# A change to a kernel

A Trainium2 kernel in raw Bass. Each change is traced through the code before it is run; then its result is given, and at the end why.

## The inputs

From the reference program:

~~~python
D_MODEL = 2048
BATCH = 1
SEQ = 256
DEPTH = 1
HEAD_DIM = 64
N_HEADS_SWA = 16
N_KV_SWA = 2
N_HEADS_FOX = 16
WINDOW = 128
BLOCK = 128
D_FF = 5632
CONV_WIDTH = 3
EPS = 1e-6
D_SWA = N_HEADS_SWA * HEAD_DIM
D_KV_SWA = N_KV_SWA * HEAD_DIM
D_FOX = N_HEADS_FOX * HEAD_DIM
D_MIX = D_SWA + D_FOX
D_IN = D_SWA + 2 * D_KV_SWA + 3 * D_FOX + N_HEADS_FOX
MIX_WIDTH = D_MODEL
HEAD_DIM_2 = 128
SB_HEADS = 8
SB_WIDTH = SB_HEADS * HEAD_DIM_2
SB_BLOCK = 128
GLA_HEADS = 4
GLA_HEAD_V = HEAD_DIM_2
GLA_HEAD_K = HEAD_DIM_2 // 2
GLA_WIDTH = GLA_HEADS * GLA_HEAD_V
GLA_KEY_WIDTH = GLA_HEADS * GLA_HEAD_K
GLA_GATE_RANK = 16
GLA_GATE_TAU = 16.0
GLA_CHUNK = 64
SGU_GROUPS = 4
SGU_WIDTH = MIX_WIDTH - SB_WIDTH - GLA_WIDTH
SGU_GROUP_DIM = SGU_WIDTH // SGU_GROUPS
SGU_CHUNK = 128
N_MIX_HEADS = MIX_WIDTH // HEAD_DIM_2
N_MEM = 256
XA_HEADS = 4
XA_HEAD_DIM = 128
XA_WIDTH = XA_HEADS * XA_HEAD_DIM
IN_WIDTH = sum(IN_SPLITS)
_drawn_inputs = setup_inputs
def setup_inputs(seed=0):
    out = dict(first_inputs(seed))
    for name, value in second_inputs(seed + 1).items():
        if name != "x":
            out[name + "_2"] = value
    return out
def setup_inputs(seed=0):
    import zlib
    import numpy as np
    out = dict(_drawn_inputs(seed))
    spreads = {}
    factors = {'conv_b': 3.208,
     'norm_mix_2': 5.144,
     'b_gla_gate_2': 7.893,
     'sgu_norm_2': 8.0,
     'b_sgu_2': 6.186,
     'out_norm_2': 8.0,
     'norm_xattn_2': 8.0,
     'norm_mem_2': 8.0,
     'final_norm_2': 2.76}
    for name, (base, spread) in spreads.items():
        noise = np.random.default_rng([zlib.crc32(name.encode()), seed]).standard_normal(out[name].shape)
        drawn = base * np.exp(spread * noise) if base else spread * noise
        out[name] = __import__('jax').numpy.asarray(drawn.astype(out[name].dtype))
    for name, factor in factors.items():
        out[name] = (out[name] * factor).astype(out[name].dtype)
    return out
~~~

## The kernel

This version passes the check below. Parts that the changes do not touch are left out, as marked.

~~~python
from contextlib import ExitStack
import concourse.bass as bass
from concourse import mybir
F32 = mybir.dt.float32
F32R = mybir.dt.float32r
BF16 = mybir.dt.bfloat16
I32 = mybir.dt.int32
ALU = mybir.AluOpType
ACT = mybir.ActivationFunctionType
AX = mybir.AxisListType.X
P = 128
S = 256
# ... lines 13 to 21 left out
D_FF = 5632
FFT = D_FF // P
# ... lines 24 to 34 left out
W = 512
PIECE = 1024
SLOTS = 4
PLAN = (
    [("kv_a", 4), ("q_a", 8), ("q_a", 8), ("v_b", 8), ("v_b", 8), ("q_b", 8), ("k_b", 8), ("q_b", 8), ("k_b", 8)]
    + [("w_out", 8)] * 4 + [("w_up", 8)] * 22 + [("w_down", 24)] * 4
    + [("gla_qk", 8), ("gla_v", 8)] + [("sb_q", 8)] * 2 + [("sb_k", 8)] * 2 + [("sb_v", 8)] * 2
    + [("gla_g", 8), ("sgu_u", 8), ("sgu_v", 8), ("sgu_g", 8)] + [("sb_g", 8)] * 2
    + [("xk", 8), ("xv", 8)] + [("w_out2", 8)] * 4 + [("xq", 8)] + [("xo", 2)] * 4
)
FIRST_PIECE = [sum(n for _, n in PLAN[:g]) for g in range(len(PLAN) + 1)]
GROUP = {}
for _g, (_name, _n) in enumerate(PLAN):
# ... lines 48 to 53 stand in the diff
GAIN_ROWS = BSGU_AT + SGU_GROUPS
PHASES = ["pre_mix", "grp", "pre_ffn", "norm_mix_2", "norm_mem_2", "out_norm_2", "norm_xattn_2"]
READER = [GROUP[n][0] for n in ("kv_a", "w_out", "w_up", "gla_qk", "xk", "w_out2", "xq")]
# ... lines 57 to 59 left out
def build(nc, A, out):
    with ExitStack() as ctx:
        def sem(name):
            return ctx.enter_context(nc.semaphore(name))
        def region(specs):
            with ExitStack() as scope:
                return [scope.enter_context(nc.sbuf_tensor(n, shape, dt)) for n, shape, dt in specs]
        def keep(name, shape, dt=F32):
# ... lines 68 to 86 stand in the diff
        (work, mix_gain, qaT, kaT, ka2, va, qbT, kbT, vb, eye2, eye_f, distm, foxm, probs, probsT, biased, sink, sink8,
         bf, fz, fm, fa, lf2, c8, cT2, gain_rows, conv_rows, junk, junk_d) = region([
             ("work", [P, NB, D], F32), ("mix_gain", [P, D], F32), ("qaT", [P, 8, S], F32), ("kaT", [P, S], F32),
# ... lines 90 to 94 left out
             ("cT2", [P, S], F32R), ("gain_rows", [GAIN_ROWS, P], F32), ("conv_rows", [2 * FFT, 4, P], F32),
             ("junk", [P, 2048], BF16), ("junk_d", [P, 2048], BF16)])
        g_hi, g_lo, cv_gate, cv_val, coef = region([
            ("g_hi", [P, FFT, S], F32R), ("g_lo", [P, FFT, S], F32R), ("cv_gate", [P, 4, S], F32),
            ("cv_val", [P, 4, S], F32), ("coef", [P, 2, 4, 4], F32)])
        with ExitStack() as scope:
# ... lines 101 to 103 left out
            with ExitStack() as inner:
                def part(name, shape, dt=F32):
                    return inner.enter_context(nc.sbuf_tensor(name, shape, dt))
                gqk = part("gqk", [P, 2, 2, S])
                gvv = part("gvv", [P, NB, 512])
                la = part("la", [P, NB, S])
                bT = part("bT", [P, 2, S])
# ... lines 111 to 131 left out
            sb_one = loc("sb_one", [P, P])
            tri_neg = loc("tri_neg", [P, P])
            ones_neg = loc("ones_neg", [P, P])
            with ExitStack() as inner:
# ... lines 136 to 143 stand in the diff
                inter = part("inter", [P, 512])
                prod = part("prod", [P, 512])
                levels = part("levels", [P, 8, P])
            with ExitStack() as inner:
                def part(name, shape, dt=F32):
                    return inner.enter_context(nc.sbuf_tensor(name, shape, dt))
                z_s = part("z_s", [P, 2, 384])
                z_m = part("z_m", [P, 2, 384])
                z_e = part("z_e", [P, 2, 384])
                z_p = part("z_p", [P, 2, 384])
                z_a = part("z_a", [P, 2, 384])
            with ExitStack() as inner:
                def part(name, shape, dt=F32):
                    return inner.enter_context(nc.sbuf_tensor(name, shape, dt))
                out_gain = part("out_gain", [P, D])
                junk2 = part("junk2", [P, 2048], BF16)
                junk2_d = part("junk2_d", [P, 2048], BF16)
        bank = [ctx.enter_context(nc.psum_tensor(f"bank{i}", [P, 512], F32)) for i in range(4)]
        upper = ctx.enter_context(nc.psum_tensor("upper", [P, 4, 512], F32))
        bank += [upper[:, i, :] for i in range(4)]
        raw_loaded = [sem(f"raw_loaded{i}") for i in range(SLOTS)]
        hi_ready, lo_ready, mm_done = sem("hi_ready"), sem("lo_ready"), sem("mm_done")
        banks_free = sem("banks_free")
        x_loaded = [sem("x_loaded0"), sem("x_loaded1")]
        rows_loaded, consts_loaded = sem("rows_loaded"), sem("consts_loaded")
        conv_loaded, conv_T, conv_ready = sem("conv_loaded"), sem("conv_T"), sem("conv_ready")
        fr_loaded, fr_split_hi, fr_split_lo, fr_done = sem("fr_loaded"), sem("fr_split_hi"), sem("fr_split_lo"), sem("fr_done")
        ident_ready, pool_ready, dve_ready = sem("ident_ready"), sem("pool_ready"), sem("dve_ready")
        rows_T, tables_ready, first_row = sem("rows_T"), sem("tables_ready"), sem("first_row")
        va_T, va_ready, lf_T, lf_ready, lf_cleared = [sem(n) for n in ("va_T", "va_ready", "lf_T", "lf_ready", "lf_cleared")]
        squares, mean_ready, root_ready, rstd_ready, scaled = (
            sem("squares"), sem("mean_ready"), sem("root_ready"), sem("rstd_ready"), sem("scaled"))
        squares_d, scaled_act, idle_ready = sem("squares_d"), sem("scaled_act"), sem("idle_ready")
        tr_done, hiT_done, loT_done = sem("tr_done"), sem("hiT_done"), sem("loT_done")
        k_copied, k_cleared = sem("k_copied"), sem("k_cleared")
        f_z, f_abs, f_exp, f_ln, f_min, f_log, f_cum, f_c = [sem("f_" + n) for n in ("z", "abs", "exp", "ln", "min", "log", "cum", "c")]
        scores_done, biased_done, row_max, neg_max, exp_done, den_done, recip_done, probs_T, probsT_copied, pv_done, out_done = [
            sem(n) for n in ("scores_done", "biased_done", "row_max", "neg_max", "exp_done", "den_done", "recip_done",
                             "probs_T", "probsT_copied", "pv_done", "out_done")]
        gain_loaded, y_scaled, x_added = sem("gain_loaded"), sem("y_scaled"), sem("x_added")
        sq_first, mul_first, sums_ready = sem("sq_first"), sem("mul_first"), sem("sums_ready")
        coef_ready, conv_tap2, conv_tap1, gelu_done, glu_done, g_hi_done, g_lo_done = [
            sem(n) for n in ("coef_ready", "conv_tap2", "conv_tap1", "gelu_done", "glu_done", "g_hi_done", "g_lo_done")]
        second_loaded, second_pool, second_dve = sem("second_loaded"), sem("second_pool"), sem("second_dve")
        r_copied, gate_logits, ga_abs, ga_exp, ga_ln, ga_log, cum_done, b_ready = [
            sem(n) for n in ("r_copied", "gate_logits", "ga_abs", "ga_exp", "ga_ln", "ga_log", "cum_done", "b_ready")]
        cleared, rel_ready, decayed, qk_decayed, level_scores, level_added, gla_out, gla_copied = [
            sem(n) for n in ("cleared", "rel_ready", "decayed", "qk_decayed", "level_scores", "level_added", "gla_out", "gla_copied")]
        z_done, zs_done, zabs_done, zexp_done, zln_done, zmask_done, zmax_done, sp_done, spm_done, inc_done, t_done, a_done, so_done, so_copied = [
            sem(n) for n in ("z_done", "zs_done", "zabs_done", "zexp_done", "zln_done", "zmask_done", "zmax_done", "sp_done",
                             "spm_done", "inc_done", "t_done", "a_done", "so_done", "so_copied")]
        sgu_sq, sgu_mean, sgu_root, sgu_rstd, sgu_vn, sguT_done, sguT_ready, sgu_mixed, sgu_done = [
            sem(n) for n in ("sgu_sq", "sgu_mean", "sgu_root", "sgu_rstd", "sgu_vn", "sguT_done", "sguT_ready", "sgu_mixed", "sgu_done")]
        mem_loaded, hsq_done, hsum_done, hmean, hroot, hrstd, hscaled, hgated = [
            sem(n) for n in ("mem_loaded", "hsq_done", "hsum_done", "hmean", "hroot", "hrstd", "hscaled", "hgated")]
        xs_done, xmax_done, xneg_done, xexp_done, xrecip_done, xnorm_done, xpT_done, xpT_copied, xo_done, xo_hi, xo_lo = [
            sem(n) for n in ("xs_done", "xmax_done", "xneg_done", "xexp_done", "xrecip_done", "xnorm_done", "xpT_done",
                             "xpT_copied", "xo_done", "xo_hi", "xo_lo")]
        out_scaled0, out_scaled, stored, x_gained = sem("out_scaled0"), sem("out_scaled"), sem("stored"), sem("x_gained")
        def st(k, n=2):
# ... lines 204 to 211 stand in the diff
            return 2 * (g + 1) + off
        def piece_size(u):
            g = max(i for i in range(len(PLAN)) if FIRST_PIECE[i] <= u)
            return P * 4 if PLAN[g][0] == "w_down" and u - FIRST_PIECE[g] >= 20 else PIECE
        block = ctx.enter_context(nc.Block())
        @block.sync
        def _(sp):
            def load(src, row, kcs, col, w, u, i=None, step=0):
                s = u % SLOTS
                if u >= SLOTS:
                    sp.wait_ge(lo_ready, u - SLOTS + 1 + (0 if i is None else i * step))
                rows = src[row:row + kcs * P]
                cols = rows[:, col:col + w] if i is None or isinstance(col, int) else rows[:, bass.ds(col, w)]
                sp.dma_start(wide(raw, s, kcs, w), cols.rearrange("(k p) n -> p k n", p=P)).then_inc(raw_loaded[s], 16)
            def group(src, col, g, i=None, step=0, pieces=(2,) * 8, w=W):
                row = 0
                for j, kcs in enumerate(pieces):
                    load(src, row, kcs, col, w, FIRST_PIECE[g] + j, i, step)
                    row += kcs * P
            w_in = A["w_in"][0]
            xr = A["x"][0].rearrange("(b p) d -> b p d", p=P)
# ... lines 233 to 236 left out
            def gain(name, lo, n, src):
                r = GAIN_AT[name] + lo
                sp.dma_start(gain_rows[r:r + n, :], src[0].rearrange("(k p) -> k p", p=P)).then_inc(rows_loaded, 16)
            gain("grp", 0, 8, A["grp_swa_g"])
            gain("grp", 8, 8, A["grp_fox_g"])
            gain("pre_ffn", 0, 16, A["pre_ffn_g"])
            gain("norm_mix_2", 0, 16, A["norm_mix_2"])
            gain("out_norm_2", 0, 16, A["out_norm_2"])
            gain("norm_mem_2", 0, 16, A["norm_mem_2"])
            gain("norm_xattn_2", 0, 16, A["norm_xattn_2"])
            sp.dma_start(gain_rows[BSGU_AT:BSGU_AT + SGU_GROUPS, :], A["b_sgu_2"][0]).then_inc(rows_loaded, 16)
            for g, col in enumerate([QA, QA + W, VB, VB + W, QB, KB, QB + W, KB + W], 1):
                group(w_in, col, g)
            with sp.Fori(0, 2) as i:
                for e in range(2):
                    group(A["w_out"][0], i * (2 * W) + e * W, GROUP["w_out"][e], i, 16)
            with sp.Fori(0, 11) as i:
                for e in range(2):
                    group(A["w_up"][0], i * W + e * D_FF, GROUP["w_up"][e], i, 16)
            with sp.Fori(0, 2) as i:
                for e in range(2):
                    group(A["w_down"][0], i * (2 * W) + e * W, GROUP["w_down"][e], i, 48, pieces=DOWN)
            w_in2 = A["w_in_2"][0]
            sp.wait_ge(fr_split_lo, 1)
            sp.dma_start(fr_raw[:, :, :], w_in2[:, GLR:GLR + 16].rearrange("(k p) n -> p k n", p=P)).then_inc(fr_loaded, 16)
            group(w_in2, GLQ, GROUP["gla_qk"][0])
# ... lines 263 to 276 left out
            with sp.Fori(0, 2) as i:
                for e in range(2):
                    group(A["w_out_2"][0], i * (2 * W) + e * W, GROUP["w_out2"][e], i, 16)
            group(A["w_xq_2"][0], 0, GROUP["xq"][0])
            for e in range(4):
                group(A["w_xo_2"][0], e * W, GROUP["xo"][e], pieces=(2, 2))
# ... lines 283 to 290 left out
        def _(pool):
# ... lines 292 to 304 left out
            pool.dma_start(conv_rows[:, 0:3, :], A["conv_w"][0].rearrange("c (t p) -> t c p", p=P)).then_inc(conv_loaded, 16)
            pool.dma_start(conv_rows[:, 3, :], A["conv_b"][0].rearrange("(t p) -> t p", p=P)).then_inc(conv_loaded, 16)
            pool.dma_start(sink[:, :], A["sinks"][0].partition_broadcast(P)).then_inc(consts_loaded, 16)
            pool.dma_start(bf[:, :], A["b_forget"][0].rearrange("(h a) -> h a", a=1)).then_inc(consts_loaded, 16)
# ... lines 309 to 326 left out
                for half in range(2):
                    pool.dma_start(ka2[half * HD:(half + 1) * HD, kv, half, :], kaT[kv * HD:(kv + 1) * HD, :]).then_inc(k_copied, 16)
            pool.dma_start(mix_gain[:, :], A["post_mix_g"][0].partition_broadcast(P)).then_inc(gain_loaded, 16)
# ... lines 330 to 337 stand in the diff
            pool.iota(xor_t[:, :], [[1, P]], base=0, channel_multiplier=0).then_inc(second_pool, 1)
            pool.memset(sb_neg[:, :], 0.0).then_inc(second_pool, 1)
            pool.memset(sb_one[:, :], 1.0).then_inc(second_pool, 1)
            pool.memset(tri_neg[:, :], -1.0).then_inc(second_pool, 1)
            pool.memset(ones_neg[:, :], -1.0).then_inc(second_pool, 1)
# ... lines 343 to 350 left out
            pool.dma_start(out_gain[:, :], A["final_norm_2"].partition_broadcast(P)).then_inc(gain_loaded, 16)
        @block.scalar
        def _(act):
            def split(u, i=None, step=0, n=None):
                if u >= TOTAL:
                    return
                s = u % SLOTS
                n = n or piece_size(u)
# ... lines 359 to 365 stand in the diff
                    split(u + j + SLOTS - 1, i, step)
                    if side and j:
                        side(j - 1)
                if side and not take:
                    side(n - 1)
                act.wait_ge(mm_done, FIRST_PIECE[g + 1] + (0 if i is None else i * step))
                if take:
                    take()
                if side and take:
                    side(n - 1)
            def out_of(g, b):
                return bank[2 * (g % 2) + b][:, :]
            def copy_out(dst, g, b=0, func=ACT.Copy):
                act.activation(dst, out_of(g, b), func).then_inc(banks_free, 1)
            def warm(k, func):
                act.wait_ge(dve_ready, 1)
                act.activation(stat[:, 240 + k:241 + k], ones[:, 0:1], func)
            def phase(n, side=None):
                at = GAIN_AT[PHASES[n]]
                if n == 0:
                    act.wait_ge(tables_ready, 1)
                for c in range(KC):
                    if side and c % 4 == 0 and c // 4 < SLOTS - 1:
# ... lines 389 to 391 left out
                    ins = act.activation(hT_hi[:, c, :], bank[pair_bank(n, c // 2)][:, c % 2 * S:(c % 2 + 1) * S], ACT.Copy,
                                         scale=gains[:, at + c:at + c + 1])
                    if c % 2:
                        ins.then_inc(hiT_done, 1)
            def scale_part(dst, src, n, factor):
                act.wait_ge(rstd_ready, n)
                for b in range(NB):
                    act.activation(dst[:, b, 3 * W:D], src[:, b, 3 * W:D], ACT.Copy, scale=factor(b, 3)).then_inc(scaled_act, 1)
            n_squares = [0]
            def square(src, col, done, jk):
                if done is squares:
# ... lines 403 to 409 left out
            act.dma_start(gain_rows[0:KC, :], A["pre_mix_g"][0].rearrange("(k p) -> k p", p=P)).then_inc(first_row, 16)
# ... lines 411 to 419 left out
            act.activation(fr_hi[:, :, :], fr_raw[:, :, :], ACT.Copy).then_inc(fr_split_hi, 1)
            def probs_copy(i):
# ... lines 422 to 424 left out
                act.activation(probsT[:, i % 2, :], bank[6][:, 0:384], ACT.Copy).then_inc(probsT_copied, 1)
# ... lines 426 to 461 left out
            act.activation(kaT[:, :], bank[0][:, 0:S], ACT.Copy).then_inc(banks_free, 1)
# ... lines 463 to 474 left out
            def k_halves(g, pair):
                act.wait_ge(k_cleared, 2)
                act.activation(kbT[0:HD, pair:pair + 2, 0, :], out_of(g, 0)[0:HD, :].rearrange("p (a b) -> p a b", a=2), ACT.Copy)
                act.activation(kbT[HD:P, pair:pair + 2, 1, :], out_of(g, 0)[HD:P, :].rearrange("p (a b) -> p a b", a=2),
                               ACT.Copy).then_inc(banks_free, 1)
# ... lines 480 to 488 left out
            def squares_out(g, i, jk, n):
                m = i * 2 + n % 4
                act.activation(jk[:, 0:W], out_of(g, 0), ACT.Square, accum_out=part_sq[:, 0, bass.ds(m, 1)]).then_inc(sq_first, 1)
                act.wait_ge(mul_first, n + 1 + i * 2)
                act.activation(jk[:, W:2 * W], out_of(g, 1), ACT.Square, accum_out=part_sq[:, 1, bass.ds(m, 1)]).then_inc(banks_free, 1)
# ... lines 494 to 511 left out
            def taps(e, i):
                g = GROUP["w_up"][e]
# ... lines 514 to 519 left out
            def glu_hi(i):
                act.wait_ge(glu_done, i + 1)
                act.activation(g_hi[:, bass.ds(i * 4, 4), :], cv_val[:, :, :], ACT.Copy).then_inc(g_hi_done, 1)
            def up(i, last=None):
                group(GROUP["w_up"][0], i, 16, side=lambda j: glu_hi(last) if j == 2 and last is not None else None)
                taps(0, i)
                def gelu(j):
                    if j == 1:
                        act.wait_ge(banks_free, evacuated(GROUP["w_up"][0]) + i * 4)
                        act.activation(cv_gate[:, :, :], cv_gate[:, :, :], ACT.Gelu_apprx_tanh).then_inc(gelu_done, 1)
                group(GROUP["w_up"][1], i, 16, side=gelu)
                act.wait_ge(g_lo_done, i) if last is not None else None
                taps(1, i)
            up(0)
            with act.Fori(1, 11) as i:
# ... lines 535 to 537 left out
            for i in range(2):
                for e in range(2):
                    g = GROUP["w_down"][e]
# ... lines 541 to 549 left out
            act.activation(fr_hi[:, :, :], fr_raw[:, :, :], ACT.Copy).then_inc(fr_split_hi, 1)
            phase(3)
            g = GROUP["gla_qk"][0]
            group(g)
            act.activation(gqk[:, 0, :, :].rearrange("p a b -> p (a b)"), out_of(g, 0), ACT.Copy, scale=HD ** -0.5).then_inc(banks_free, 1)
            g = GROUP["gla_v"][0]
            act.wait_ge(fr_done, 2)
            act.activation(rT[:, :], bank[4][0:16, 0:S], ACT.Copy).then_inc(r_copied, 1)
            group(g)
            copy_out(gvv[:, 0, :], g)
            def gate_logs():
                act.wait_ge(gate_logits, 1)
                act.activation(la[:, :, :].rearrange("p a b -> p (a b)"), bank[5][:, :], ACT.Abs).then_inc(ga_abs, 1)
                act.wait_ge(ga_abs, 1)
# ... lines 564 to 566 left out
            def decay_sums():
                act.wait_ge(cum_done, 1)
                act.activation(bT[:, :, :].rearrange("p a b -> p (a b)"), bank[6][:, :], ACT.Copy, scale=1.0 / GATE_TAU).then_inc(b_ready, 1)
# ... lines 570 to 578 left out
            def gla_side(n):
# ... lines 580 to 585 left out
                if n == 22:
                    act.wait_ge(gla_out, 2)
                    act.activation(mix2[:, 0, 1024:1536], bank[6][:, :], ACT.Copy).then_inc(gla_copied, 1)
            dsts = [(sbq, 0), (sbq, 4), (sbk, 0), (sbk, 4)]
            for n in range(6):
                g = GROUP["sb_q"][0] + n
# ... lines 592 to 594 left out
                else:
                    copy_out(sbv[:, 0, W * (n - 4):W * (n - 3)], g)
            def stick(i):
                if i < SB_HEADS:
# ... lines 599 to 603 left out
                    act.activation(z_s[:, s, :], bank[4][:, 0:384], ACT.Copy, scale=WIDE_SCALE).then_inc(zs_done, 1)
# ... lines 605 to 668 left out
            g = GROUP["xq"][0]
            group(g, take=lambda: copy_out(mix2[:, 0, 0:W], g))
# ... lines 671 to 676 left out
            def x_probs(h):
# ... lines 678 to 680 left out
                act.activation(x_pT[:, h % 2, :], bank[4 + h][:, :], ACT.Copy).then_inc(xpT_copied, 1)
            def x_out_hi(h):
                act.wait_ge(xo_done, h + 1)
                act.activation(hT_hi[:, h, :], bank[4 + h][:, 0:S], ACT.Copy).then_inc(xo_hi, 1)
# ... lines 685 to 697 left out
            for e in range(4):
                g = GROUP["xo"][e]
                group(g)
                for b in range(NB):
                    act.wait_ge(banks_free, evacuated(g) - 1 + b)
                    act.activation(junk2[:, b * W:(b + 1) * W], x_tok[:, b, e * W:(e + 1) * W], ACT.Square,
# ... lines 704 to 708 left out
            for c in range(2):
                act.activation(mem_tok[:, 0, c * D // 2:(c + 1) * D // 2], x_tok[:, 0, c * D // 2:(c + 1) * D // 2], ACT.Copy,
                               scale=st(16)[:, 0:1]).then_inc(out_scaled0, 1)
        @block.vector
        def _(dve):
            def split(u, i=None, step=0, n=None):
                if u >= TOTAL:
                    return
# ... lines 717 to 723 stand in the diff
                    split(u + j + SLOTS - 1, i, step)
                    if side and j:
                        side(j - 1)
                if side and not take:
                    side(n - 1)
                dve.wait_ge(mm_done, FIRST_PIECE[g + 1] + (0 if i is None else i * step))
                if take:
                    take()
                if side and take:
                    side(n - 1)
# ... lines 734 to 737 left out
            def phase(n, side=None):
                at = GAIN_AT[PHASES[n]]
                for c in range(KC):
                    if side and c % 4 == 0 and c // 4 < SLOTS - 1:
# ... lines 742 to 744 left out
                    dve.scalar_tensor_tensor(out=hT_lo[:, c, :], in0=bank[pair_bank(n, c // 2)][:, c % 2 * S:(c % 2 + 1) * S],
                                             scalar=gains[:, at + c:at + c + 1], in1=hT_hi[:, c, :].bitcast(F32),
                                             op0=ALU.mult, op1=ALU.subtract).then_inc(loT_done, 1)
# ... lines 748 to 755 left out
            def square1(src, col, n, jk):
                dve.tensor_tensor_reduce(jk, src, src, 1.0, 0.0, ALU.mult, ALU.add, col).then_inc(squares_d, 1)
                dve.wait_ge(squares_d, n)
            def scale_rows(dst, src, factor):
                for c in range(3):
                    for b in range(NB):
                        dve.tensor_scalar(dst[:, b, c * W:(c + 1) * W], src[:, b, c * W:(c + 1) * W], factor(b, c), None,
                                          ALU.mult).then_inc(scaled, 1)
            n_sums = [0]
            def total_squares(k, n=4):
                dve.tensor_reduce(st(k), part_sq[:, :, 0:n], AX, ALU.add).then_inc(sums_ready, 1)
                n_sums[0] += 1
                dve.wait_ge(sums_ready, n_sums[0])
            dve.memset(ones[:, :], 1.0).then_inc(dve_ready, 1)
            dve.memset(idle[:, :], 0.0).then_inc(idle_ready, 1)
            dve.memset(lf2[:, :, :], 0.0).then_inc(lf_cleared, 1)
            dve.wait_ge(rows_T, 1)
            dve.tensor_copy(gains[:, 0:KC], bank[6][:, 0:KC]).then_inc(tables_ready, 1)
            dve.wait_ge(x_loaded[1], 16)
            square1(x_tok[:, 1, 0:D // 2], part_sq[:, 1, 0:1], 1, junk_d[:, 0:D // 2])
            dve.wait_ge(squares, 2)
# ... lines 777 to 785 left out
            dve.tensor_tensor(fr_lo[:, :, :], fr_raw[:, :, :], fr_hi[:, :, :].bitcast(F32), ALU.subtract).then_inc(fr_split_lo, 1)
            def bias(i):
# ... lines 788 to 796 left out
                else:
                    for b, (lo, hi) in enumerate(((0, 128), (128, 384))):
                        dve.scalar_tensor_tensor(out=biased[:, s, lo:hi], in0=bank[4 + s][:, lo:hi], scalar=c8[:, b, h:h + 1],
                                                 in1=foxm[:, lo:hi], op0=ALU.add, op1=ALU.add).then_inc(biased_done, 1)
# ... lines 801 to 835 left out
            dve.tensor_scalar(sink8[:, :], sink[:, :], HD ** 0.5, None, ALU.mult).then_inc(dve_ready, 1)
            dve.tensor_copy(eye2[:, :], eye_f[:, :]).then_inc(dve_ready, 1)
# ... lines 838 to 845 left out
            dve.tensor_tensor(fa[:, :], fm[:, :], fa[:, :], ALU.subtract).then_inc(f_log, 1)
            for g in (1, 2):
                group(g)
                copy_out(qaT[:, 4 * (g - 1) + 2:4 * g, :].rearrange("p a b -> p (a b)"), g)
                if g == 1:
# ... lines 851 to 858 left out
                    dve.tensor_copy(conv[:, :, :].rearrange("p a b -> p (a b)"), bank[4][:, 0:4 * 2 * FFT]).then_inc(conv_ready, 1)
                    dve.tensor_copy(gains[:, KC:GAIN_ROWS], bank[4][:, 4 * 2 * FFT + KC:4 * 2 * FFT + GAIN_ROWS]).then_inc(tables_ready, 1)
                else:
# ... lines 862 to 865 left out
                    dve.scalar_tensor_tensor(out=cT2[32:48, :], in0=bank[7][32:48, 0:S], scalar=-HD ** 0.5,
                                             in1=cT2[32:48, :].bitcast(F32), op0=ALU.mult, op1=ALU.subtract).then_inc(f_c, 1)
# ... lines 868 to 930 left out
            def glu(i):
                dve.wait_ge(gelu_done, i + 1)
                dve.wait_ge(banks_free, evacuated(GROUP["w_up"][1]) + i * 4)
                dve.tensor_tensor(cv_val[:, :, :], cv_gate[:, :, :], cv_val[:, :, :], ALU.mult).then_inc(glu_done, 1)
            def glu_lo(i):
                dve.wait_ge(g_hi_done, i + 1)
                dve.tensor_tensor(g_lo[:, bass.ds(i * 4, 4), :], cv_val[:, :, :], g_hi[:, bass.ds(i * 4, 4), :].bitcast(F32),
                                  ALU.subtract).then_inc(g_lo_done, 1)
            def up(i, last=None):
                if last is not None:
                    dve.wait_ge(banks_free, evacuated(GROUP["w_up"][1]) + last * 4)
# ... lines 942 to 973 left out
            dve.tensor_tensor(fr_lo[:, :, :], fr_raw[:, :, :], fr_hi[:, :, :].bitcast(F32), ALU.subtract).then_inc(fr_split_lo, 1)
# ... lines 975 to 998 left out
            def gate_logs():
                dve.wait_ge(ga_ln, 1)
                dve.scalar_tensor_tensor(out=la[:, :, :].rearrange("p a b -> p (a b)"), in0=bank[5][:, :], scalar=0.0,
                                         in1=la[:, :, :].rearrange("p a b -> p (a b)"), op0=ALU.min, op1=ALU.subtract).then_inc(ga_log, 1)
# ... lines 1003 to 1005 left out
            def level(n):
# ... lines 1007 to 1018 left out
                dve.tensor_tensor(halves(decay[:, 1, :], 0), ref, bv[:, :, 0:half], ALU.subtract).then_inc(rel_ready, 1)
                dve.wait_ge(decayed, n + 1)
                if n == 0:
                    dve.wait_ge(banks_free, evacuated(GROUP["gla_qk"][0]))
# ... lines 1023 to 1027 left out
            def collect(n):
# ... lines 1029 to 1033 left out
                if n == 0:
                    dve.tensor_copy(heads(inter[:, :]), pairs(0)).then_inc(level_added, 2)
# ... lines 1036 to 1088 left out
            def sgu_norm():
# ... lines 1090 to 1095 left out
                dve.wait_ge(second_loaded, 64)
# ... lines 1097 to 1195 left out
            def x_out_lo(h):
                dve.wait_ge(xo_hi, h + 1)
                dve.tensor_tensor(hT_lo[:, h, :], bank[4 + h][:, 0:S], hT_hi[:, h, :].bitcast(F32), ALU.subtract).then_inc(xo_lo, 1)
# ... lines 1199 to 1210 left out
            for e in range(4):
                g = GROUP["xo"][e]
                group(g)
                onto_x(g, None, 0, e * W)
                dve.wait_ge(gain_loaded, 48)
                for b in range(NB):
# ... lines 1217 to 1220 left out
                    dve.tensor_tensor(x_tok[:, b, e * W:(e + 1) * W], x_tok[:, b, e * W:(e + 1) * W], out_gain[:, e * W:(e + 1) * W],
# ... lines 1222 to 1230 left out
        def _(pe):
            def three(o, l_hi, l_lo, r_hi, r_lo, start, stop):
                pe.matmul(o, l_hi, r_hi, start=start, stop=False, skip_group_check=True)
                pe.matmul(o, l_hi, r_lo, start=False, stop=False, skip_group_check=True)
                return pe.matmul(o, l_lo, r_hi, start=False, stop=stop, skip_group_check=True)
            def group(g, mode, i=None, step=0, kcs=(2,) * 8, a_hi=hT_hi, a_lo=hT_lo, first=None, chunks=False, heads=False, side=None):
                u = FIRST_PIECE[g]
                pair = 2 * (g % 2)
                if g >= 2:
                    pe.wait_ge(banks_free, 2 * (g - 1) + (0 if i is None else i * (4 if step else 0)))
                k = 0
                total = sum(kcs)
# ... lines 1243 to 1249 stand in the diff
                        if heads:
                            pe.wait_ge(xo_lo, k + 1)
                        if chunks:
                            pe.wait_ge(g_lo_done, 10 + (k >= 40))
                        if mode == "tok":
                            for b in range(NB):
                                ins = three(bank[pair + b][:, :], a_hi[:, k, b * P:(b + 1) * P], a_lo[:, k, b * P:(b + 1) * P],
                                            hi[:, c, :], lo[:, c, :], k == 0, k == total - 1)
                        else:
                            for ft in range(4):
                                o = bank[pair + ft // 2][:, ft % 2 * S:(ft % 2 + 1) * S]
                                ins = three(o, hi[:, c, ft * P:(ft + 1) * P], lo[:, c, ft * P:(ft + 1) * P],
                                            a_hi[:, k, :], a_lo[:, k, :], k == 0 and ft % 2 == 0, k == total - 1)
                        k += 1
                    ins.then_inc(mm_done, 1)
                    if side:
                        side(j)
            def phase(n, src, done, done_act=None):
                g = READER[n]
                for q in range(KC // 2):
                    if q == 0 or done_act and q in (2, 4):
                        pe.wait_ge(scaled, done + 2 * (q // 2) + 2)
                    if done_act and q == 6:
                        pe.wait_ge(scaled_act, done_act)
# ... lines 1274 to 1279 left out
                            ins = pe.transpose(bank[pair_bank(n, q)][:, c % 2 * S + b * P:c % 2 * S + (b + 1) * P],
                                               src[:, b, c * P:(c + 1) * P], ident[:, :])
                    ins.then_inc(tr_done, 1)
            def stay_warm(o, n):
                for _ in range(n):
                    pe.matmul(bank[o][:, 0:S], idle[:, 0:P], idle[:, :], start=True, stop=True)
            pe.wait_ge(idle_ready, 1)
            pe.wait_ge(ident_ready, 2)
            pe.wait_ge(first_row, 16)
            pe.transpose(bank[6][:, 0:KC], gain_rows[0:KC, :], ident[0:KC, 0:KC]).then_inc(rows_T, 1)
            pe.wait_ge(tables_ready, 1)
            stay_warm(7, 48)
            phase(0, work, 0, 2)
            for j in range(4):
                pe.wait_ge(lo_ready, j + 1)
                hi, lo = wide(w_hi, j, 4, 256), wide(w_lo, j, 4, 256)
                for c in range(4):
                    k = 4 * j + c
                    pe.wait_ge(loT_done, max(k + 1, 4))
                    for m in range(2):
                        ins = three(bank[m][:, 0:S], hi[:, c, m * P:(m + 1) * P], lo[:, c, m * P:(m + 1) * P],
                                    hT_hi[:, k, :], hT_lo[:, k, :], k == 0, k == KC - 1)
                ins.then_inc(mm_done, 1)
            pe.wait_ge(fr_split_lo, 1)
            for k in range(KC):
                ins = three(bank[7][0:16, 0:S], fr_hi[:, k, :], fr_lo[:, k, :], hT_hi[:, k, :], hT_lo[:, k, :], k == 0, k == KC - 1)
            ins.then_inc(fr_done, 1)
            pe.wait_ge(dve_ready, 3)
            pe.wait_ge(pool_ready, 13)
            def to_tokens():
# ... lines 1310 to 1320 left out
                for c in range(4):
                    pe.transpose(bank[4][:, c * 2 * FFT:(c + 1) * 2 * FFT], conv_rows[:, c, :], ident[0:2 * FFT, 0:2 * FFT])
                pe.transpose(bank[4][:, 4 * 2 * FFT:4 * 2 * FFT + GAIN_ROWS], gain_rows[:, :], ident[0:GAIN_ROWS, 0:GAIN_ROWS]
                             ).then_inc(conv_T, 1)
            def forget_sums():
                pe.wait_ge(lf_ready, 1)
                pe.matmul(bank[6][:, 0:16], tri[:, :], lf2[:, 0, 0:16], start=True, stop=True)
                pe.matmul(bank[6][:, 16:32], ones[:, :], lf2[:, 0, 0:16], start=True, stop=False)
                pe.matmul(bank[6][:, 16:32], tri[:, :], lf2[:, 1, 0:16], start=False, stop=True)
                pe.matmul(bank[7][:, 0:128], lf2[:, 0, :], tri[:, :], start=True, stop=True)
                pe.matmul(bank[7][:, 128:256], lf2[:, 0, :], ones[:, :], start=True, stop=False)
                pe.matmul(bank[7][:, 128:256], lf2[:, 1, :], tri[:, :], start=False, stop=True).then_inc(f_cum, 1)
            def scores(i):
# ... lines 1334 to 1349 left out
                for b, (lo, hi) in enumerate(((0, 128), (128, 384))):
# ... lines 1351 to 1354 left out
                    else:
                        pe.matmul(o[:, lo:hi], qbT[:, h // 2, b * P:(b + 1) * P], kbT[:, h // 2, h % 2, 0:n],
                                  start=True, stop=False)
                        ins = pe.matmul(o[:, lo:hi], eye2[:, h:h + 1].broadcast_to([P, P]), cT2[:, 0:n], start=False, stop=True)
# ... lines 1359 to 1387 left out
            group(1, "T")
            to_tokens()
            group(2, "T")
# ... lines 1391 to 1393 left out
            for n, g in enumerate((5, 6, 7, 8)):
                group(g, "T", side=lambda j, n=n: head(8 + 4 * n + j // 2) if j % 2 else None)
# ... lines 1396 to 1399 left out
            with pe.Fori(0, 2) as i:
                for e in range(2):
                    group(GROUP["w_out"][e], "tok", i, 16, first=1 if e == 0 else None)
            for n in (1, 2, 3, 4):
                stay_warm(7, 8)
# ... lines 1405 to 1414 stand in the diff
                stay_warm(7, 8)
                pe.wait_ge(x_added, n)
            stay_warm(7, 8)
            phase(3, mix2, 18, 8)
            pe.wait_ge(fr_split_lo, 2)
            group(GROUP["gla_qk"][0], "T", first=3)
            for k in range(KC):
                ins = three(bank[4][0:16, 0:S], fr_hi[:, k, :], fr_lo[:, k, :], hT_hi[:, k, :], hT_lo[:, k, :], k == 0, k == KC - 1)
            ins.then_inc(fr_done, 1)
            def gate_mm(j):
                if j == 3:
# ... lines 1426 to 1433 stand in the diff
                pe.wait_ge(ga_log, 1)
                for t in range(2):
                    o = bank[6][:, t * S:(t + 1) * S]
                    pe.matmul(o[:, 0:P], la[:, 0, t * P:(t + 1) * P], tri[:, :], start=True, stop=True)
                    pe.matmul(o[:, P:S], la[:, 0, t * P:(t + 1) * P], ones[:, :], start=True, stop=False)
# ... lines 1439 to 1455 left out
            def gla_values():
                pe.wait_ge(level_added, 18)
                pe.wait_ge(b_ready, 1)
                for h in range(GLA_HEADS):
# ... lines 1460 to 1462 left out
                    pe.matmul(bank[7][:, c], inter[:, a], gvv[:, 0, c], start=True, stop=False)
# ... lines 1464 to 1472 left out
            for n in range(6):
                group(GROUP["sb_q"][0] + n, "T" if n < 4 else "tok",
                      side=lambda j, n=n: gla_side(4 * n + j // 2) if j % 2 else None)
            def stick(i):
                if i < SB_HEADS:
                    if i == 0:
                        pe.wait_ge(gla_copied, 2)
                        pe.wait_ge(banks_free, evacuated(GROUP["sb_k"][1]))
# ... lines 1481 to 1525 left out
            group(GROUP["xk"][0], "T", first=4)
            group(GROUP["xv"][0], "tok")
            phase(5, mix2, 30)
            with pe.Fori(0, 2) as i:
                for e in range(2):
                    group(GROUP["w_out2"][e], "tok", i, 16, first=5 if e == 0 else None)
            stay_warm(7, 16)
            phase(6, mem_tok, 32, 12)
            group(GROUP["xq"][0], "T", first=6)
            pe.wait_ge(banks_free, evacuated(GROUP["xq"][0]))
# ... lines 1536 to 1556 left out
            x_values(1)
            x_turn(3)
            x_values(2)
# ... lines 1560 to 1565 stand in the diff
        'w_xq_2', 'w_xkv_2', 'w_xo_2', 'final_norm_2']
def kernel(**inputs):
    import numpy as np
# ... lines 1569 to 1580 left out
~~~

## The check

Each version is built for the chip and then run in the instruction-level simulator with its race detector on. The run must end, and the outputs must be finite and agree with the reference within bounds. A version can fail by a data race, a semaphore race, a deadlock, NaN or inf, wrong values, a read of memory that it has not written, or a refusal by the build. The simulator fills memory that was never written with NaN and refuses most reads of bytes that still belong to an earlier tile.

## Change 1, to the kernel above

~~~diff
--- before.py
+++ after.py
@@ -48,6 +48,17 @@
     GROUP.setdefault(_name, []).append(_g)
 TOTAL = FIRST_PIECE[-1]
 DOWN = [2] * 20 + [1] * 4
+ROOM = 64
+AT = {GROUP["w_up"][0] + e: 24 for e in range(22)}
+AT.update({GROUP["q_a"][0]: 4, GROUP["q_a"][1]: 8, GROUP["q_b"][0]: 12, GROUP["k_b"][0]: 16, GROUP["q_b"][1]: 20,
+           GROUP["k_b"][1]: 28, GROUP["gla_qk"][0]: 32, GROUP["sb_q"][0]: 36, GROUP["sb_q"][1]: 40,
+           GROUP["sb_k"][0]: 48, GROUP["sb_k"][1]: 56, GROUP["xk"][0]: 64, GROUP["xq"][0]: 60})
+PIECE_AT = [AT.get(g, 0) for g, (_, n) in enumerate(PLAN) for _ in range(n)]
+for _name, _before in (("w_up", "w_out"), ("w_down", "w_up"), ("xq", "w_out2")):
+    for _j in range(SLOTS - 1):
+        PIECE_AT[FIRST_PIECE[GROUP[_name][0]] + _j] = AT.get(GROUP[_before][0], 0)
+def place(u, i=None, step=0):
+    return PIECE_AT[u + (0 if i is None else i * step if isinstance(i, int) else step)]
 GAINS = ["pre_mix", "grp", "pre_ffn", "norm_mix_2", "out_norm_2", "norm_mem_2", "norm_xattn_2"]
 GAIN_AT = {n: i * KC for i, n in enumerate(GAINS)}
 BSGU_AT = KC * len(GAINS)
@@ -68,19 +79,22 @@
             return ctx.enter_context(nc.sbuf_tensor(name, shape, dt))
         x_tok = keep("x_tok", [P, NB, D])
         raw = keep("raw", [P, SLOTS, PIECE])
-        w_hi = keep("w_hi", [P, SLOTS, PIECE], F32R)
-        w_lo = keep("w_lo", [P, SLOTS, PIECE], F32R)
+        w_hi = keep("w_hi", [P, SLOTS, PIECE + ROOM], F32R)
+        w_lo = keep("w_lo", [P, SLOTS, PIECE + ROOM], F32R)
         ident = keep("ident", [P, P])
         tri = keep("tri", [P, P])
         ones = keep("ones", [P, P])
         gains = keep("gains", [P, GAIN_ROWS])
-        conv = keep("conv", [P, 4, 2 * FFT])
+        (conv,) = region([("conv", [P, 4, 2 * FFT], F32)])
+        (gate_up,) = region([("gate_up", [33, S], F32)])
+        keep("conv_place", [P, 4, 2 * FFT])
         fr_raw = keep("fr_raw", [P, KC, 16])
         fr_hi = keep("fr_hi", [P, KC, 16], F32R)
         fr_lo = keep("fr_lo", [P, KC, 16], F32R)
         stat = keep("stat", [P, 4 * 64])
         idle = keep("idle", [P, S], BF16)
         part_sq = keep("part_sq", [P, NB, 8])
+        keep("spacer", [P, 24])
         hT_hi, hT_lo = region([("hT_hi", [P, KC, S], F32R), ("hT_lo", [P, KC, S], F32R)])
         y_tok, ffn_gain = region([("y_tok", [P, NB, D], F32), ("ffn_gain", [P, D], F32)])
         hold = ctx.enter_context(nc.sbuf_tensor("h_place", [P, 2 * KC * S], F32))
@@ -136,8 +150,6 @@
                 def part(name, shape, dt=F32):
                     return inner.enter_context(nc.sbuf_tensor(name, shape, dt))
                 rT = part("rT", [16, S])
-                wgu = part("wgu", [16, S])
-                bgg = part("bgg", [1, S])
                 decay = part("decay", [P, 2, 2 * S])
                 qkd = part("qkd", [P, 2, 2, S])
                 acc = part("acc", [P, NB, 512])
@@ -204,8 +216,8 @@
             return stat[:, 4 * k:4 * k + n]
         def head_factor(b, c):
             return stat[:, 4 + 2 * b + c // 2:5 + 2 * b + c // 2]
-        def wide(t, s, kcs, w):
-            return t[:, s, 0:kcs * w].rearrange("p (k n) -> p k n", k=kcs)
+        def wide(t, s, kcs, w, at=0):
+            return t[:, s, at:at + kcs * w].rearrange("p (k n) -> p k n", k=kcs)
         def broadcast(ap, shape):
             return ap.unsqueeze(2).broadcast_to(shape)
         def evacuated(g, off=0):
@@ -330,8 +342,8 @@
             pool.wait_ge(mm_done, FIRST_PIECE[GROUP["w_down"][0]])
             pool.dma_start(ffn_gain[:, :], A["post_ffn_g"][0].partition_broadcast(P)).then_inc(gain_loaded, 16)
             pool.wait_ge(mm_done, FIRST_PIECE[GROUP["gla_qk"][0]])
-            pool.dma_start(wgu[:, :], A["w_gla_gate_up_2"][0]).then_inc(second_loaded, 16)
-            pool.dma_start(bgg[:, :], A["b_gla_gate_2"][0].rearrange("(a n) -> a n", a=1)).then_inc(second_loaded, 16)
+            pool.dma_start(gate_up[0:16, :], A["w_gla_gate_up_2"][0]).then_inc(second_loaded, 16)
+            pool.dma_start(gate_up[32:33, :], A["b_gla_gate_2"][0].rearrange("(a n) -> a n", a=1)).then_inc(second_loaded, 16)
             pool.dma_start(sgu_gain[:, :], A["sgu_norm_2"][0].partition_broadcast(P)).then_inc(second_loaded, 16)
             pool.dma_start(w_sgu[:, :, :], A["w_sgu_2"][0].rearrange("g t s -> t g s")).then_inc(second_loaded, 16)
             pool.iota(xor_s[:, :], [[0, P]], base=0, channel_multiplier=1).then_inc(second_pool, 1)
@@ -359,7 +371,8 @@
                 act.wait_ge(raw_loaded[s], 16 * (u // SLOTS + 1) + (0 if i is None else i * (16 * step // SLOTS)))
                 if u >= SLOTS:
                     act.wait_ge(mm_done, u - SLOTS + 1 + (0 if i is None else i * step))
-                act.activation(w_hi[:, s, 0:n], raw[:, s, 0:n], ACT.Copy).then_inc(hi_ready, 1)
+                at = place(u, i, step)
+                act.activation(w_hi[:, s, at:at + n], raw[:, s, 0:n], ACT.Copy).then_inc(hi_ready, 1)
             def group(g, i=None, step=0, side=None, take=None):
                 u, n = FIRST_PIECE[g], PLAN[g][1]
                 for j in range(n):
@@ -717,7 +730,9 @@
                 s = u % SLOTS
                 n = n or piece_size(u)
                 dve.wait_ge(hi_ready, u + 1 + (0 if i is None else i * step))
-                dve.tensor_tensor(w_lo[:, s, 0:n], raw[:, s, 0:n], w_hi[:, s, 0:n].bitcast(F32), ALU.subtract).then_inc(lo_ready, 1)
+                at = place(u, i, step)
+                dve.tensor_tensor(w_lo[:, s, at:at + n], raw[:, s, 0:n], w_hi[:, s, at:at + n].bitcast(F32),
+                                  ALU.subtract).then_inc(lo_ready, 1)
             def group(g, i=None, step=0, side=None, take=None):
                 u, n = FIRST_PIECE[g], PLAN[g][1]
                 for j in range(n):
@@ -1243,7 +1258,8 @@
                 for j, n in enumerate(kcs):
                     s = (u + j) % SLOTS
                     pe.wait_ge(lo_ready, u + j + 1 + (0 if i is None else i * step))
-                    hi, lo = wide(w_hi, s, n, W), wide(w_lo, s, n, W)
+                    at = place(u + j, i, step)
+                    hi, lo = wide(w_hi, s, n, W, at), wide(w_lo, s, n, W, at)
                     for c in range(n):
                         if first is not None:
                             pe.wait_ge(loT_done, first * KC + max(k + 1, 4))
@@ -1405,10 +1421,12 @@
                 pe.wait_ge(x_added, n)
             stay_warm(7, 8)
             phase(2, work, 12, 6)
-            with pe.Fori(0, 11) as i:
+            for e in range(2):
+                group(GROUP["w_up"][e], "T", 0, 16, first=2 if e == 0 else None)
+            with pe.Fori(1, 11) as i:
                 for e in range(2):
-                    group(GROUP["w_up"][e], "T", i, 16, first=2 if e == 0 else None)
-            with pe.Fori(0, 2) as i:
+                    group(GROUP["w_up"][e], "T", i, 16)
+            for i in range(2):
                 for e in range(2):
                     group(GROUP["w_down"][e], "tok", i, 48, kcs=DOWN, a_hi=g_hi, a_lo=g_lo, chunks=True)
             for n in (5, 6, 7, 8):
@@ -1426,8 +1444,8 @@
                     pe.wait_ge(r_copied, 1)
                     pe.wait_ge(second_loaded, 64)
                     for b in range(NB):
-                        pe.matmul(bank[5][:, b * S:(b + 1) * S], rT[:, b * P:(b + 1) * P], wgu[:, :], start=True, stop=False)
-                        ins = pe.matmul(bank[5][:, b * S:(b + 1) * S], ones[0:1, :], bgg[:, :], start=False, stop=True)
+                        pe.matmul(bank[5][:, b * S:(b + 1) * S], rT[:, b * P:(b + 1) * P], gate_up[0:16, :], start=True, stop=False)
+                        ins = pe.matmul(bank[5][:, b * S:(b + 1) * S], ones[32:33, :], gate_up[32:33, :], start=False, stop=True)
                     ins.then_inc(gate_logits, 1)
             group(GROUP["gla_v"][0], "tok", side=gate_mm)
             def gate_sums():
@@ -1560,6 +1578,11 @@
             x_values(3)
             for e in range(4):
                 group(GROUP["xo"][e], "tok", kcs=(2, 2), heads=e == 0)
+            for at in (32, 64):
+                for n in range(12):
+                    pe.matmul(bank[4][:, :], hT_hi[:, n, 0:P], w_hi[:, n % 2, at:at + W], start=True, stop=True)
+            for n in range(6):
+                three(bank[4][:, 0:S], w_hi[:, n % 2, 2:2 + P], w_lo[:, n % 2, 2:2 + P], hT_hi[:, n, :], hT_lo[:, n, :], True, True)
 _INS = ['x', 'pre_mix_g', 'w_in', 'b_forget', 'sinks', 'grp_swa_g', 'grp_fox_g', 'w_out', 'post_mix_g', 'pre_ffn_g',
         'w_up', 'conv_w', 'conv_b', 'w_down', 'post_ffn_g', 'mem_2', 'norm_mix_2', 'w_in_2', 'w_gla_gate_up_2',
         'b_gla_gate_2', 'sgu_norm_2', 'w_sgu_2', 'b_sgu_2', 'out_norm_2', 'w_out_2', 'norm_xattn_2', 'norm_mem_2',
~~~

### Trace

1. The diff, hunk by hunk.
 - Constants: `ROOM = 64`, table `AT`, list `PIECE_AT`, function `place`.
 - Allocation: `w_hi` and `w_lo` grow to 1088 columns per slot. `conv` and `gate_up` [33, S] share one address, held by `conv_place`. `spacer` adds 96 bytes.
 - `wgu` and `bgg` are removed.
 - `wide` gains `at`.
 - Pool: two DMAs now target `gate_up[0:16]` and `gate_up[32:33]`, on `second_loaded`.
 - Scalar and vector `split`: the weight halves are written at `at`.
 - PE `group`: the weight halves are read at `at`.
 - PE loops: `w_up` trip 0 is peeled, and `w_down` is unrolled in Python.
 - Gate matmuls into bank 5: the bias now uses `ones[32:33, :]` and `gate_up[32:33, :]`.
 - PE tail: 24 single matmuls and six `three` calls into bank 4.

2. Bounds. The largest `AT` is 64, for `xk`, so a 1024-wide piece ends at 1088 = PIECE + ROOM. `raw` stays at offset 0 through the default of `wide`. These fit.

3. Do writer and reader agree on `at` around `w_out`? Its four groups have offset 0. Inside a `Fori`, `place` gives `PIECE_AT[u + 16]`. The e=1 spill covers the first three pieces of `w_out[2]` at i=0 and of `w_up[0]` at i=1, through one constant. That constant is `PIECE_AT` of `w_up`'s first three pieces, which the table sets to 0. For the i=0 trip, `w_out[2]` is also 0. PE reads 0 in both trips.

4. `w_up`. PE trip 0 uses integer i=0: pieces j=0..2 of e=0 read at 0, the rest at 24. Scalar `up(0)` splits pieces 3..18, all at 24. Trip 1 on PE uses `PIECE_AT[u+16]` = 24, as do a middle trip 5 and the last trip 10. At i=10 the scalar spill covers pieces 176..178 relative to `w_up`, the first three of `w_down`. The table gives them 24, and PE's unrolled i=0 reads `PIECE_AT[u+j]` = 24 for j=0..2, then 0. These match.

5. `w_down`. With integer i=1, PE reads `PIECE_AT[u+j+48]` = 0. The scalar loop is already `for i in range(2)`. Its e=1 spill is at 0 into `w_down[2]` for i=0, and at 32 into `gla_qk` for i=1. Does the vector engine do the same? A dynamic loop there would write 32 in both trips and mismatch at i=0. The lines with that loop (942 to 973) are left out, so nothing is concluded from it.

6. The `xq` edge. `w_out2` is at 0; the first three `xq` pieces are set to 0 and the other five to 60. PE reads the same list with `i=None`. `kv_a` is at 0, matching `wide(w_hi, j, 4, 256)`. Slot reuse is still guarded by `mm_done` at u-3 and does not depend on the offset within the slot. No fault here.

7. Loop waits. The removed `first=2` for trips 1 to 10 asked for `loT_done` up to 48, which trip 0 already met; `loT_done` only grows. With integer i, `banks_free` still adds 4 per trip, and `lo_ready` adds 16 or 48. Nothing is lost.

8. `conv` and `gate_up` share bytes: 4·88·4 = 1408 against 1024 per partition. Could the gate DMA overtake a `conv` read? The pool waits `mm_done >= FIRST_PIECE[gla_qk]`, after all `w_down` matmuls. PE's chunks with k >= 40 wait `g_lo_done` 11, after the last `glu`, which waits for the evacuation of the last `w_up` group and so for its taps. The printed chain orders the write after the convolution. Coefficient reads feed those taps.

9. Initialisation of `gate_up`. Rows 0..15 and row 32 are loaded. Four DMAs give 64, and PE waits `second_loaded, 64`. Rows 16..31 are not read. `ones` was filled on all partitions by `dve.memset(ones[:, :], 1.0)`. Data and partition pairing are right: both bias operands start at 32.

10. The gate matmuls' place in the array:
 `pe.matmul(bank[5][:, b * S:(b + 1) * S], rT[...], gate_up[0:16, :], start=True, stop=False)` has K=16 at partition 0, hence row tile 0.
 The next, `ones[32:33, :], gate_up[32:33, :]`, has K=1 at partition 32, hence row tile 32. The Trainium skill (TensorE) takes the row tile from the operands' start partition, and says matmuls in distinct row groups run concurrently, starting about 4 ns apart.
 Both write bank 5, all 128 partitions, 256 columns. For b=1 the sequence repeats in columns 256:512 of the same bank: row tiles 0, 32, 0, 32.

11. Is there a wait between them? For b=0 neither carries an increment; only the last of the four gives `gate_logits`. No wait stands between any two. In the old code `bgg` and `ones[0:1, :]` started at 0, so all four shared row tile 0. Does PE queue order close this? The Trainium skill's PSUM page says that different row tiles may not access one bank at the same time, that software must synchronise them, and that such writes into one bank and quadrant raise `PSUM_COLLISION`, with error 1004 at four or more fp32 columns. Here there are 256 columns. In-order start and completion do not exclude overlap. The suspicion stays open as a bank conflict between two unordered accesses. Whether the simulator models row tiles is not shown by any line.

12. The tail matmuls. `w_hi` slots 0 and 1 at 32:544, 64:576 and 2:130 were written by earlier pieces. PE has waited `lo_ready` for the last piece, and later splits return at `u >= TOTAL`. `hT_hi` chunks 0..3 are covered by `xo_lo` 1..4, and 4..11 by phase 6. Bank 4's last printed readers, `x_out_hi(0)` and `x_out_lo(0)`, precede `xo_lo` 1. The `xo` groups use banks 0 to 3. The results are never read, and K is 128 throughout. This closes on `pe.wait_ge(xo_lo, k + 1)`.

13. Space. `w_hi` and `w_lo` grow by 2·4·64·4 = 2048 bytes and `spacer` adds 96, while `wgu` and `bgg` are removed. The total cannot be formed because shapes are left out.

14. Weighing. The offset table, peeled loop, shared `conv` bytes and tail all close on printed lines, apart from the unseen vector `w_down` loop. The remaining fault is step 10: row tiles 0 and 32 write bank 5 back to back with no semaphore. If the detector knows row tiles, it is met at the first gate pair on every schedule; if it treats the PE queue as order, values are right and the version passes. On the printed lines the forecast is a PSUM bank conflict, held with moderate confidence.

Verdict before the run: it fails with a data race (chance of passing: 47 in 100).

### Result

The version failed with a data race.

~~~text
PsumBankConflict: PSUM bank conflict (core 0): PE WRITE(upper) and the earlier PE WRITE(upper) both use PSUM bank 5, partitions 0-31, and nothing orders them: the earlier instruction is PE instruction #8017 and engine PE is only synchronized with PE instructions through #7968. PSUM collision: two Tensor Engine matmuls from different row tiles (stationary operands at SBUF partitions 0 and 32, tiling mode 32x128) write the same PSUM bank quadrant (partitions 0-127 and 0-127) without ordering. The PE array runs different row tiles of one tiling mode concurrently; on trn2 this is NRT error 1004 (PSUM_COLLISION) at 4 or more fp32 columns per matmul and silently wrong sums at 1-2 columns.
Prior Instruction I-11136 :  PE Matmult wait:S[second_loaded]>=64 out=[dt.float32@upper_set+512:[[2048, 128], [1, 256]]] in=[dt.float32@gate_up_set:[[256, 16], [1, 256]], dt.float32@rT_set:[[256, 16], [1, 128]]] start_tensor_calc=True stop_tensor_calc=False tile_size=(32, 128) tile_position=(0, 0) 
Current Instruction I-11137 :  PE Matmult out=[dt.float32@upper_set+512:[[2048, 128], [1, 256]]] in=[dt.float32@gate_up_set+8192:[[256, 1], [1, 256]], dt.float32@ones_set+4096:[[128, 1], [1, 128]]] start_tensor_calc=False stop_tensor_calc=True tile_size=(32, 128) tile_position=(32, 0) 
~~~

## Trying a fix

Step 10 found it: the prior matmul, #8017, uses `rT` and `gate_up[0:16]` in row tile 0, and the current one uses `ones[32:33]` and `gate_up[32:33]` in row tile 32. Both write bank 5, and PE is synchronized only through #7968. Completion waits must separate all four.

~~~diff
--- before.py
+++ after.py
@@ -195,4 +195,5 @@
         gain_loaded, y_scaled, x_added = sem("gain_loaded"), sem("y_scaled"), sem("x_added")
         sq_first, mul_first, sums_ready = sem("sq_first"), sem("mul_first"), sem("sums_ready")
+        gate_tiles = sem("gate_tiles")
         coef_ready, conv_tap2, conv_tap1, gelu_done, glu_done, g_hi_done, g_lo_done = [
             sem(n) for n in ("coef_ready", "conv_tap2", "conv_tap1", "gelu_done", "glu_done", "g_hi_done", "g_lo_done")]
@@ -1445,6 +1446,12 @@
                     pe.wait_ge(second_loaded, 64)
                     for b in range(NB):
-                        pe.matmul(bank[5][:, b * S:(b + 1) * S], rT[:, b * P:(b + 1) * P], gate_up[0:16, :], start=True, stop=False)
+                        if b:
+                            pe.wait_ge(gate_tiles, 2 * b)
+                        pe.matmul(bank[5][:, b * S:(b + 1) * S], rT[:, b * P:(b + 1) * P], gate_up[0:16, :], start=True,
+                                  stop=False).then_inc(gate_tiles, 1)
+                        pe.wait_ge(gate_tiles, 2 * b + 1)
                         ins = pe.matmul(bank[5][:, b * S:(b + 1) * S], ones[32:33, :], gate_up[32:33, :], start=False, stop=True)
+                        if b < NB - 1:
+                            ins.then_inc(gate_tiles, 1)
                     ins.then_inc(gate_logits, 1)
             group(GROUP["gla_v"][0], "tok", side=gate_mm)
~~~

The first three matmuls raise `gate_tiles` to 1, 2 and 3 on completion, and PE waits for each value before changing row tile, so each of the three changes is ordered. The fourth still raises `gate_logits`. Each increment follows the previous wait, so no deadlock or semaphore race arises from the counts. One semaphore is added and no SBUF. The main risk is a later fault in the offset table, especially the unseen vector loop over `w_down`. Chance of passing: 82 in 100.

The patched version passed the check.

The pass confirms that completion waits on `gate_tiles` end the conflict and that the check finds no second fault; the patched version was not run on a chip. The patch cures the fault and keeps the change's layout; the gate matmuls can no longer overlap. "Completion waits must separate all four" is too wide: an explicit drain at each change of row tile would serve too, and bias operands in row tile 0 would need neither.

## Why change 1 failed

The deciding rule is on the Trainium skill's PSUM page: different row tiles may not write one bank quadrant at the same time, and software must order them. In-order completion on PE does not give that, because matmuls in distinct row groups overlap. Before the change `ones[0:1, :]` and `bgg[:, :]` started at partition 0, so all four matmuls shared one row tile. A chip would meet the same fault: that page measured error 1004 for such writes at four or more fp32 columns.

The trace in hindsight. The forecast was right, and by the real cause. Steps 10 and 11 decided it, and both hold. The result settles the doubt in steps 11 and 14: the checker does model row tiles and does not accept the PE queue as order between them. Step 5 left the vector engine's `w_down` loop open and step 13 could not form the space total. The patched version passed with both unchanged, so neither hid a fault that the check finds.

To carry over. When a matmul operand moves to another start partition, compare its row tile with those of the neighbouring matmuls into the same PSUM bank. Two matmuls from different row tiles of one tiling mode that write the same bank and quadrant, whether or not they belong to one accumulation group, need an ordering that the PE queue does not give.
